# A change to a kernel

A Trainium2 kernel in raw Bass. Each change is traced through the code before it is run; then its result is given, and at the end why.

## The inputs

From the reference program:

~~~python
D_MODEL = 1024
BATCH = 1
SEQ = 1024
DEPTH = 2
DEC_BATCH = 8
DEC_SEQ = 4
PAST_LEN = 256
PAGE_SIZE = 128
N_A_LAYERS = DEPTH // 2
N_B_LAYERS = DEPTH - N_A_LAYERS
D_RNN = D_MODEL
N_RG_BLOCKS = 8
RG_BLOCK = D_RNN // N_RG_BLOCKS
RG_CONV_W = 4
RG_C = 8.0
HEAD_DIM = 64
N_HEADS = D_MODEL // (2 * HEAD_DIM)
D_K = N_HEADS * 2 * HEAD_DIM
D_V = N_HEADS * 2 * HEAD_DIM
ATTN_SCALE = HEAD_DIM ** -0.5
D_FF = 3 * D_MODEL
FFN_CONV_W = 3
N_BUCKETS = 32
MAX_DISTANCE = 128
Q_BLOCK = 128
EPS = 1e-6
NEG_INF = -1e30
kernel_name = 'yoco_rglru_diffattn_step'
~~~

The reference program's inputs, by name, type and shape:

~~~text
x_prompt: float32 [1, 1024, 1024]
x_sample: float32 [8, 4, 1024]
state_rglru_h: float32 [1, 8, 1024]
state_rglru_conv: float32 [1, 8, 3, 1024]
state_ffn_conv: float32 [2, 8, 2, 6144]
cache_k: float32 [20, 128, 8, 2, 64]
cache_v: float32 [20, 128, 8, 128]
page_table: int32 [8, 2]
rel_bias: float32 [32, 8]
norm_mix: float32 [2, 1024]
norm_ffn: float32 [2, 1024]
final_norm: float32 [1024]
rg_w_in: float32 [1, 1024, 2048]
rg_conv_w: float32 [1, 4, 1024]
rg_conv_b: float32 [1, 1024]
rg_w_a: float32 [1, 8, 128, 128]
rg_b_a: float32 [1, 1024]
rg_w_x: float32 [1, 8, 128, 128]
rg_b_x: float32 [1, 1024]
rg_lambda: float32 [1, 1024]
rg_w_out: float32 [1, 1024, 1024]
kv_norm: float32 [1024]
w_kv: float32 [1024, 2048]
attn_w_q: float32 [1, 1024, 1024]
lam_q1: float32 [1, 64]
lam_k1: float32 [1, 64]
lam_q2: float32 [1, 64]
lam_k2: float32 [1, 64]
attn_subln: float32 [1, 128]
attn_w_o: float32 [1, 1024, 1024]
ffn_w_up: float32 [2, 1024, 6144]
ffn_conv_w: float32 [2, 3, 6144]
ffn_conv_b: float32 [2, 6144]
ffn_w_down: float32 [2, 3072, 1024]
~~~

## The kernel

This version passes the check below. Parts that the changes do not touch are left out, as marked.

~~~python
from contextlib import ExitStack
import numpy as np
import concourse.bass as bass
from concourse import mybir
P = 128
D = 1024
KT = D // P
SEQ = 1024
NB, NS = 8, 4
TS = NB * NS
T = SEQ + TS
NCH = 3
CH = T // NCH
# ... lines 14 to 17 left out
NH = 8
HD = 64
DFF = 3072
FT = DFF // P
GROUPS = FT // 2
# ... lines 23 to 39 left out
F_ACCS = 12 * GROUPS
A_A = A_F0 + F_ACCS
A_O = A_A + 2
A_F1 = A_O + KT
# ... lines 44 to 57 left out
def accs_after():
# ... lines 59 to 69 left out
        return r
    out += ffn(A_F0)
    out += [A_A + 1, A_A + 2] + [None] * (3 * NH - 2)
    out += [A_O + o + 1 for o in range(KT)]
    return out + ffn(A_F1)
AFTER = accs_after()
assert len(AFTER) == NU
C_GMIX0, C_GFFN0, C_GKV, C_GMIX1, C_GFFN1, C_GOUT = (8 * i for i in range(6))
C_RGW = 48
C_RGB = C_RGW + RW * KT
C_BA = C_RGB + KT
C_BX = C_BA + KT
C_LAM = C_BX + KT
C_SUB = C_LAM + KT
C_FW = C_SUB + 1
NFC = (FW + 1) * 2 * FT
NCOL = C_FW + 2 * NFC
# ... lines 87 to 92 stand in the diff
TILES = (0, 7, 1, 6, 2, 5, 3, 4)
STEPS = NH * 8
LEAD = 24
FIRST = 28
RATE = 9
PRODUCTS = (3 * NH - 2) * NCH * KT
def tile_of(g):
    return TILES[g % 8]
def halves(g):
    return tile_of(g) // 4 + 1
def filled(g):
    return LEAD if g < 0 else FIRST if g == 0 else min(16 + RATE * (g + 1), PRODUCTS)
def portion(g):
    return (filled(g) - filled(g - 1)) // 3
def chunks_by(g, more):
    return (filled(g - 1) + more) // KT
def ring_order():
    order = []
    for g in range(STEPS + 3):
        h, t = divmod(g, 8)
        if 2 <= g < STEPS + 2:
            order += [("w", g - 2, b) for b in range(halves(g - 2))]
        if g < STEPS and t == 2:
            order += [("v", h, 0), ("v", h, 1), ("v", h, 2)]
        if g < STEPS and t in (0, 2, 4):
            order.append((("scores", "weights", "output")[t // 2], h))
        if g < STEPS and t == 5:
# ... lines 120 to 122 left out
        if g < STEPS and h and t >= 6:
            order.append(("ot", h - 1, t - 6))
        if g == STEPS - 1:
            order.append(("squares",))
    return order + [("ot", NH - 1, 0), ("ot", NH - 1, 1)]
EV = {e: n for n, e in enumerate(ring_order())}
def program(nc, I, O, S):
# ... lines 130 to 132 left out
    with ExitStack() as ctx:
        top = [(nc.sbuf_base + 63) // 64 * 64]
        def at(name, shape, dt, offset):
            assert offset + 4 * int(np.prod(shape[1:])) <= nc.sbuf_usable_end, name
            return nc.alloc_sbuf_tensor_at(name, shape, dt, offset=offset)
        def sb(name, shape, dt=F32):
            t = at(name, shape, dt, top[0])
            top[0] += (4 * int(np.prod(shape[1:])) + 31) // 32 * 32
            return t
        b0 = top[0]
        X = sb("x", [P, KT, T])
        a0 = top[0]
        Y = sb("y", [P, KT, T])
        n0 = top[0]
        XNH = sb("xn_hi", [P, KT, T], F32R)
        XNL = sb("xn_lo", [P, KT, T], F32R)
        n1 = top[0]
        w0 = top[0]
        WRAW = sb("w_raw", [P, 2, KT, P])
        WHI = sb("w_hi", [P, 2, KT, P], F32R)
        WLO = sb("w_lo", [P, 2, KT, P], F32R)
        w1 = top[0]
# ... lines 155 to 160 stand in the diff
        HBX = sb("half_b_x", [P, KT])
        SP2 = sb("softplus_twice", [P, KT])
        SPM = sb("softplus_minus_4", [P, KT])
        SPT = sb("softplus_tmp", [P, 4, KT])
        NLAM = sb("neg_lambda", [P, 4])
        SUBG = sb("subln_scaled", [P, 1])
        CROW = sb("sample_row_factor", [P, 1])
        T8 = sb("tmp8", [P, NB])
        RST = sb("rg_conv_state", [P, KT, NB, RW - 1])
        H0 = sb("rg_h_state", [P, KT, NB])
        RTAIL = sb("rg_conv_tails", [P, KT, NB + 1, RW - 1])
        HTAIL = sb("rg_h_tails", [P, KT, NB + 1])
        r0 = top[0]
        RINV = sb("inverse_rms", [P, T])
        l0 = top[0]
        LINEW = 1088
        Z = [sb(f"line{i}", [P, LINEW]) for i in range(7)]
        c0 = top[0]
        XC1 = sb("xc1", [P, LINEW])
        XCH = sb("xc_hi", [P, T], F32R)
        XCL = sb("xc_lo", [P, T], F32R)
        f0 = top[0]
        FST = sb("ffn_state", [P, 2 * FT, NB, FW - 1])
        FTAIL = sb("ffn_tails", [P, 2 * FT, NB + 1, FW - 1])
        GRAW = sb("gate_w_raw", [P, 2, 2, P])
        GHI = sb("gate_w_hi", [P, 2, 2, P], F32R)
        GLO = sb("gate_w_lo", [P, 2, 2, P], F32R)
        LAMV = at("lam_vectors", [P, 4, HD], F32, a0)
        LAMP = at("lam_products", [P, 2, HD], F32, a0 + 1024)
        TAB = at("bias_table", [BUCKETS + 1, NH], F32, a0 + 2048)
        HOT = at("one_hot", [BUCKETS + 1, LINE], F32, a0 + 4096)
        BLN = at("bias_line", [NH, LINE], F32, a0 + 4096 + 4 * LINE)
        HHI = at("h_hi", [P, 4, T], F32R, a0)
        HLO = at("h_lo", [P, 4, T], F32R, a0 + 16 * T)
        def region(lo, hi):
            o = [lo]
            def place(name, shape, dt=F32):
                t = at(name, shape, dt, o[0])
                o[0] += (4 * int(np.prod(shape[1:])) + 31) // 32 * 32
                assert o[0] <= hi, name
                return t
# ... lines 202 to 207 stand in the diff
                hi.append(place(f"{name}_high{p}", [P, SEQ], F32R))
                lo.append(place(f"{name}_low{p}", [P, SEQ], F32R))
        KC = xr("k_pages", [P, NB * NPG, PAGE])
        VC = xr("v_pages", [P, NB * NPG, P])
        RAW = [yr(f"raw{p}", [P, T]) for p in range(2)]
        V = [yr(f"v{p}", [P, KT, P]) for p in range(2)]
        PR0 = [zr(f"probs0_{p}", [P, 512 + 512 * (p % 2)]) for p in range(4)]
        PR1 = [zr(f"probs1_{p}", [P, 512 + 512 * p]) for p in range(2)]
        PR = (PR0, PR1)
        WTS = [zr(f"w_t{p}", [P, 512 + 512 * p]) for p in range(2)]
        OTB = zr("o_t_head", [P, SEQ])
        SPR = zr("sample_probs", [P, SCOLS])
        JUNK = zr("square_out", [P, P])
        BIAS = cr("bias_strip", [P, 2, SEQ])
        SBI = cr("sample_bias", [P, SCOLS + NS])
        PT = cr("pages", [1, NB * NPG], I32)
        SMK = cr("sample_mask", [P, TS + 2])
        QP = cr("q_padded", [P, 272])
        KS = cr("k_sample", [P, TS])
        VS = cr("v_sample", [P, P])
        OQ = fr("o_q", [P, 2, 8, P])
        OSM = fr("o_sample", [P, NH, TS])
        OSQ = fr("o_sample_sq", [P, NH, TS])
        SW = fr("sample_w_t", [P, NPG, TS])
        SWN = fr("sample_w_new_t", [P, TS])
        SOUT = fr("sample_out", [P, SBB, P])
        SC1 = fr("sample_c1", [P, NPG, TS])
        SCN = fr("sample_c1_new", [TS, TS])
# ... lines 236 to 240 left out
        PS = ctx.enter_context(nc.psum_tensor("psum", [P, 8, 512], F32))
        def sem(name):
            return ctx.enter_context(nc.semaphore(name))
        w_in = [sem("w_in0"), sem("w_in1")]
        w_hi, w_lo = sem("w_hi"), sem("w_lo")
        g_in = [sem("g_in0"), sem("g_in1")]
        g_hi, g_lo = sem("g_hi"), sem("g_lo")
        acc_done = sem("acc_done")
        acc_free = [sem("acc_free0"), sem("acc_free1")]
        sq_done, sum_done, sum_mm, root_done = (
            sem(n) for n in ("sq_done", "sum_done", "sum_mm", "root_done"))
        nhi_done, nlo_done, xn_free, yt_done = (
            sem(n) for n in ("nhi_done", "nlo_done", "xn_free", "yt_done"))
        x_in = [sem(f"x_in{k}") for k in range(KT)]
        c_in, lam_in, tab_in, rst_in, fst_in = (
            sem(n) for n in ("c_in", "lam_in", "tab_in", "rst_in", "fst_in"))
        pool_const, act_const, dve_const, scal_done = (
            sem(n) for n in ("pool_const", "act_const", "dve_const", "scal_done"))
        line_mm, line_read, row_out, line_out = (
            sem(n) for n in ("line_mm", "line_read", "row_out", "line_out"))
        rec_in = sem("rec_in")
        rec_state, rec_tap, rec_used, xc_ready, xch_ready, xcl_ready, gel_ready, s_ready, sqrt_ready, h_done, y_done = (
            sem(n) for n in ("rec_state", "rec_tap", "rec_used", "xc_ready", "xch_ready", "xcl_ready",
                             "gel_ready", "s_ready", "sqrt_ready", "h_done", "y_done"))
        FS = [{n: sem(f"{n}{i}") for n in ("u_state", "u_used", "tap_done", "vc_ready", "gc_ready", "gg_ready",
                                           "hf_ready", "hh_ready", "hl_ready", "tail_out")}
              for i in range(2)]
        x_out, x_back = sem("x_out"), sem("x_back")
        w_gain = sem("w_gain")
        chunk_done, raw_done = sem("chunk_done"), sem("raw_done")
        qkh_done, qkl_done = sem("qkh_done"), sem("qkl_done")
        q0_ready = sem("q0_ready")
        q_zero, qs_done, ks_done = sem("q_zero"), sem("qs_done"), sem("ks_done")
        kv_out = [sem("kv_out0"), sem("kv_out1")]
        ev_done, ev_free = sem("ev_done"), [sem("ev_free0"), sem("ev_free1")]
        bias_in = [sem("bias_in0"), sem("bias_in1")]
        s_done, ttr_done, e_done, wc_done = (
            sem(n) for n in ("s_done", "ttr_done", "e_done", "wc_done"))
        osq_done, var_done, std_done, on_done = (
            sem(n) for n in ("osq_done", "var_done", "std_done", "on_done"))
        o_out, o_back = sem("o_out"), [sem(f"o_back{h}") for h in range(NH - 2)]
        pages_in, kc_in, vc_in, sb_in = (sem(n) for n in ("pages_in", "kc_in", "vc_in", "sb_in"))
        mask_in, sb_ready, sexp_done, spn_done, sc1_done, sw_done = (
# ... lines 284 to 289 stand in the diff
        block = ctx.enter_context(nc.Block())
        def col(c, n=None):
            return COL[:, c:c + 1] if n is None else COL[:, bass.ds(n + c, 1)]
        XCS = (Z[0], XC1)
        def taps_line(n):
            return Z[2] if n else Z[6]
        def as_acc(line):
            return line.rearrange("p (c t) -> p c t", c=NCH)
        def acc(a):
            s = a % 2
            return PS[:, 3 * s:3 * s + 3, 0:CH]
        def tile(region, k, i=None, m=1):
            if i is None:
                return region[:, k, :]
            return region[:, bass.ds(i * m + k, 1), :].rearrange("p a t -> p (a t)")
        def samples(line, hist):
            return line[:, hist + SEQ:hist + SEQ + NB * (hist + NS)].rearrange(
                "p (b s) -> p b s", b=NB)
        def val(base, i=None, m=0):
# ... lines 309 to 311 left out
        def wait_read(eng, a, i=None, m=0):
            eng.wait_ge(acc_free[a % 2], val(a // 2 + 1, i, m // 2))
# ... lines 314 to 342 left out
        def _(sp):
# ... lines 344 to 379 left out
            def strip(h):
                line = S["line"][h:h + 1, P - 1:P - 1 + P * (LINE - 1)]
                sp.dma_start(BIAS[:, h % 2], line.rearrange("h (p m) -> p (h m)", m=LINE - 1)[:, 0:SEQ]
                             ).then_inc(bias_in[h % 2], 16)
            def sample_bias(h):
                for r in range(NS):
                    off = REL0 - PAST - r
                    sp.dma_start(SBI[r:P:NS, TS:SCOLS + NS],
# ... lines 388 to 434 left out
                sp.wait_ge(o_out, 16 * (h + 1))
                sp.dma_start(XNL[:, h, 0:SEQ].bitcast(F32), S["o"][:, h, :]).then_inc(o_back[h], 16)
            wait_event(sp, "output", NH - 1)
            sp.wait_ge(s_done, 16 * (NH - 1))
            sp.wait_ge(x_out, 16)
            sp.dma_start(X[:, :, :], S["x"]).then_inc(x_back, 16)
            pairs(U_O + 2, NU)
            for k in range(KT):
                sp.wait_ge(yt_done, k + 1)
                sp.dma_start(O["y"][:, k, :], Y[:, k, :]).then_inc(y_out, 16)
            sp.wait_ge(y_out, 16 * KT)
            sp.wait_ge(rg_out, 32)
            for s in range(2):
                sp.wait_ge(kv_out[s], outs_by(3 * NH - 2 + s))
                sp.wait_ge(FS[s]["tail_out"], 16)
        @block.gpsimd
        def _(pool):
            pool.memset(ONES[:, :], 1.0).then_inc(pool_const, 1)
            pool.memset(EPSC[:, :], EPS).then_inc(pool_const, 1)
            pool.memset(IDENT[:, :], 0.0).then_inc(pool_const, 1)
            pool.wait_ge(pool_const, 3)
            pool.affine_select(out=IDENT[:, :], in_=IDENT[:, :], compare_op=ALU.not_equal, fill=1.0,
                               base=0, pattern=[[-1, P]], channel_multiplier=1).then_inc(pool_const, 1)
            def split(u, used, i=None, m=0, stride=0):
                s = u % 2
                if used:
                    pool.wait_ge(acc_done, val(used, i, stride))
                pool.wait_ge(w_in[s], val(16 * (u // 2 + 1), i, 8 * m))
                pool.tensor_scalar(WHI[:, s], WRAW[:, s], 1.0, 0.0, ALU.mult, ALU.add
                                   ).then_inc(w_hi, 1)
                pool.wait_ge(w_hi, val(u + 1, i, m))
                pool.tensor_tensor(WLO[:, s], WRAW[:, s], WHI[:, s].bitcast(F32), ALU.subtract
                                   ).then_inc(w_lo, 1)
            def straight(lo, hi):
                for u in range(lo, hi):
                    split(u, AFTER[u - 2] if u >= 2 else 0)
            def turns(u0, m, n):
                stride = AFTER[u0 + m] - AFTER[u0]
                used = [AFTER[u0 + j - 2] for j in range(m)]
                assert m % 2 == 0 and all(AFTER[u0 + j + i * m - 2] == used[j] + i * stride
# ... lines 475 to 543 left out
        def _(pe):
            def product(s, k, a, hi, lo, start, stop, whi=WHI, wlo=WLO):
                for w, r, first, final in ((whi, hi, True, False), (wlo, hi, False, False),
                                           (whi, lo, False, True)):
                    for c in range(NCH):
                        last = pe.matmul(PS[:, 3 * (a % 2) + c, 0:CH], w[:, s, k, :],
                                         r[:, c * CH:(c + 1) * CH],
# ... lines 551 to 562 left out
            def norm_sum(r):
                if r:
                    pe.wait_ge(root_done, 2 * r)
# ... lines 566 to 568 left out
                pe.matmul(PS[:, 6, :], ONES[:, :], Z[2][:, 0:512], start=True, stop=True)
                pe.matmul(PS[:, 7, :], ONES[:, :], Z[2][:, 512:SEQ], start=True, stop=True)
                pe.matmul(PS[:, 2, CH:CH + TS], ONES[:, :], Z[2][:, SEQ:T], start=True, stop=True
                          ).then_inc(sum_mm, 1)
            def bias_line():
                pe.wait_ge(root_done, 2)
# ... lines 575 to 677 left out
            def fill(n):
                for j in range(pos[0], min(pos[0] + n, PRODUCTS)):
# ... lines 680 to 687 left out
                    s, cols = (U_A + m) % 2, slice(c * CH, (c + 1) * CH)
                    pe.matmul(PS[:, q % 2, 0:CH], WHI[:, s, k, :], XNH[:, k, cols],
                              start=(k == 0), stop=False)
                    pe.matmul(PS[:, q % 2, 0:CH], WLO[:, s, k, :], XNH[:, k, cols],
                              start=False, stop=False)
                    last = pe.matmul(PS[:, q % 2, 0:CH], WHI[:, s, k, :], XNL[:, k, cols],
# ... lines 694 to 701 left out
            def scores(g):
# ... lines 703 to 709 left out
                for b in range(0, n, 512):
                    w = min(512, n - b)
                    for j, (q, k) in enumerate(((QHI, KHI), (QLO, KHI), (QHI, KLO))):
                        for c in range(2):
                            rows = slice(c * HD, (c + 1) * HD)
                            last = pe.matmul(PS[:, 2 + 2 * c + b // 512, 0:w],
                                             q[p][rows, i * P:(i + 1) * P], k[p][rows, b:b + w],
# ... lines 717 to 737 left out
            def turn_values(h):
# ... lines 739 to 748 left out
                pe.transpose(PS[0:TS, z, 0:P], RAW[n % 2][:, SEQ:T], IDENT[:, :]).then_inc(ev_done, 1)
            def sample_scores(h):
# ... lines 751 to 754 left out
                for bb in range(SBB):
                    for j in range(SG):
                        b = SG * bb + j
                        pe.matmul(PS[32 * j:32 * (j + 1), z, 0:TS], QP[:, 32 * b:32 * (b + 1)], KS[:, :],
                                  start=(bb == 0), stop=(bb == SBB - 1))
                for bb in range(SBB):
                    for j in range(SG):
                        b = SG * bb + j
                        last = pe.matmul(PS[32 * j:32 * (j + 1), z, TS:SCOLS],
# ... lines 764 to 767 left out
            def sample_weights(h):
                pe.wait_ge(spn_done, h + 1)
                z = open_event("weights", h)
                pe.transpose(PS[0:TS, z, 0:P], SPR[:, 0:TS], IDENT[:, :])
                for g in range(NPG):
                    last = pe.transpose(PS[:, z, (g + 1) * P:(g + 2) * P],
                                        SPR[:, TS + g * P:TS + (g + 1) * P], IDENT[:, :])
# ... lines 775 to 801 left out
            def project(k, j, chunks):
# ... lines 803 to 805 left out
                for c in chunks:
                    cols = slice(c * CH, (c + 1) * CH)
                    z = 3 * j + c
                    pe.matmul(PS[:, z, 0:CH], WHI[:, j, k, :], XNH[:, k, cols],
                              start=(k == 0), stop=False)
                    pe.matmul(PS[:, z, 0:CH], WLO[:, j, k, :], XNH[:, k, cols],
                              start=False, stop=False)
                    last = pe.matmul(PS[:, z, 0:CH], WHI[:, j, k, :], XNL[:, k, cols],
# ... lines 814 to 817 left out
            for g in range(STEPS):
# ... lines 819 to 839 left out
                if g == STEPS - 4:
                    pe.wait_ge(raw_done, PRODUCTS // KT)
                if g >= STEPS - 4:
                    project(g - (STEPS - 4), 0, (0, 1))
            pe.wait_ge(sosq_done, 1)
            z = open_event("squares")
            pe.matmul(PS[:, z, 0:NH * TS], ONES[:, :], OSQ[:, :, :].rearrange("p h t -> p (h t)"),
                      start=True, stop=True).then_inc(ev_done, 1)
            project(4, 0, (0, 1))
            pe.wait_ge(ttr_done, 2 * STEPS)
            turn_weights(STEPS - 2)
            values(STEPS - 3)
            for k in range(3):
                project(k, 1, (0, 1))
            turn_weights(STEPS - 1)
            values(STEPS - 2)
# ... lines 856 to 858 left out
                project(5, j, (0, 1))
            values(STEPS - 1)
            pe.wait_ge(osl_done, 1)
            for k in range(6):
                project(k, 0, (2,))
            project(6, 0, range(NCH))
            turn_output(NH - 1, 0)
            turn_output(NH - 1, 1)
            for k in range(6):
                project(k, 1, (2,))
            project(7, 0, range(NCH))
            for k in range(6, NH):
                project(k, 1, range(NCH))
            for s in range(2, KT):
                unit(U_O + s, A_O + s, release=(s == KT - 1))
            wait_event_read(pe, "ot", NH - 1, 0)
            wait_event_read(pe, "ot", NH - 1, 1)
# ... lines 876 to 889 stand in the diff
            def square(r, k):
                if k >= 2:
                    act.wait_ge(sum_done, (KT - 1) * r + max(1, k - 2))
                act.activation(Z[k % 2][:, 0:T], X[:, k, :], ACT.Square).then_inc(sq_done, 1)
            def high(gain, k):
                act.activation(XNH[:, k, :], X[:, k, :], ACT.Copy, scale=col(gain + k)
                               ).then_inc(nhi_done, 1)
            def root(r):
                act.wait_ge(sum_mm, r + 1)
                act.activation(RINV[:, 0:SEQ].rearrange("p (b t) -> p b t", b=2), PS[:, 6:8, :],
                               ACT.Sqrt, bias=EPSC[:, :], scale=1.0 / D).then_inc(root_done, 1)
                act.activation(RINV[:, SEQ:T], PS[:, 2, CH:CH + TS], ACT.Sqrt, bias=EPSC[:, :],
                               scale=1.0 / D).then_inc(root_done, 1)
            def norm_after_units(r, a0, gain, released):
                for k in range(KT - 1):
                    wait_read(act, a0 + k)
                    square(r, k)
# ... lines 907 to 912 left out
                root(r)
            act.wait_ge(pool_const, 4)
            act.activation(CARRY[:, 10:11], EPSC[:, :], ACT.Copy)
            def raw(n):
                act.wait_ge(sum_done, KT - 1)
                wait_acc(act, acc_rec(n))
                act.activation(as_acc((Z[1], Z[3])[n][:, 0:T]), acc(acc_rec(n)), ACT.Copy
                               ).then_inc(acc_free[acc_rec(n) % 2], 1)
            def bias_line():
                act.wait_ge(line_mm, 1)
                act.activation(BLN[:, 0:SEQ].rearrange("h (c n) -> h c n", c=2), PS[0:NH, 6:8, :],
                               ACT.Copy, scale=-1.0).then_inc(line_read, 1)
# ... lines 925 to 927 left out
            def weights_high(u):
                act.wait_ge(w_in[u], 16)
                act.activation(WHI[:, u], WRAW[:, u], ACT.Copy).then_inc(w_hi, 1)
# ... lines 931 to 938 left out
            act.activation(SPT[:, 1], SPT[:, 0], ACT.Exp, scale=-1.0).then_inc(act_const, 1)
            root(0)
# ... lines 941 to 946 left out
            def tap(n):
                act.wait_ge(rec_used, n + 1)
                act.activation(samples(Z[4], RW - 1)[:, :, 0:RW - 1], RST[:, n], ACT.Copy
# ... lines 950 to 956 left out
                act.activation(taps_line(n)[:, 0:m], Z[4][:, 0:m], ACT.Identity, scale=col(C_RGW + n),
                               bias=col(C_RGB + n)).then_inc(rec_tap, 1)
            def xc_high(n):
# ... lines 960 to 962 left out
                act.activation(XCH[:, :], XCS[n % 2][:, 0:T], ACT.Copy).then_inc(xch_ready, 1)
# ... lines 964 to 967 left out
            def tanhs(n):
# ... lines 969 to 973 left out
                act.activation(as_acc(Z[6][:, 0:T]), acc(acc_diag(n)), ACT.Tanh, scale=0.5,
                               bias=HBA[:, n:n + 1]).then_inc(acc_free[acc_diag(n) % 2], 1)
                wait_acc(act, acc_diag(n) + 1)
                act.wait_ge(h_done, n + 1)
                act.activation(as_acc(Z[1][:, 0:T]), acc(acc_diag(n) + 1), ACT.Tanh, scale=0.5,
                               bias=HBX[:, n:n + 1]).then_inc(acc_free[(acc_diag(n) + 1) % 2], 1)
            def recurrence(n):
# ... lines 981 to 983 left out
                act.activation(Z[2][:, 0:T], Z[6][:, 0:T], ACT.Tanh, scale=SP2[:, n:n + 1],
                               bias=SP2[:, n:n + 1]).then_inc(s_ready, 1)
                act.activation(Z[3][:, 0:T], Z[6][:, 0:T], ACT.Exp, scale=SPM[:, n:n + 1],
                               bias=SPM[:, n:n + 1])
                act.wait_ge(s_ready, n + 1)
                act.activation(Z[2][:, 0:T], Z[2][:, 0:T], ACT.Sqrt).then_inc(sqrt_ready, 1)
            def y_high(k):
                act.wait_ge(y_done, k + 1)
                act.wait_ge(xn_free, k + 1) if k < KT - 1 else wait_acc(act, acc_gate(KT - 1))
                act.activation(XNH[:, k, :], Y[:, k, :], ACT.Copy).then_inc(nhi_done, 1)
# ... lines 994 to 1018 left out
            act.dma_start(S["line"].rearrange("h (p i) -> p h i", p=P),
# ... lines 1020 to 1022 left out
            def ffn(l, a0):
                q = FS[l]
                TMP = (Z[6], Z[3])
                def up(g, i=None):
                    for t in range(2):
                        f = 2 * g + t
                        for v in range(2):
# ... lines 1030 to 1035 left out
                            act.activation(samples(Z[4 + v], FW - 1)[:, :, 0:FW - 1], src, ACT.Copy
# ... lines 1037 to 1046 left out
                            act.activation(TMP[v][:, 0:m], Z[4 + v][:, 0:m], ACT.Identity,
                                           scale=w0, bias=wb).then_inc(q["tap_done"], 1)
# ... lines 1049 to 1054 left out
                        act.activation(HHI[:, f % 4, :], Z[2][:, 0:T], ACT.Copy
# ... lines 1056 to 1067 left out
            for k in range(KT):
                wait_read(act, down_acc(A_F0, GROUPS - 1, k))
                act.activation(XNH[:, k, :], X[:, k, :], ACT.Copy).then_inc(nhi_done, 1)
# ... lines 1071 to 1074 left out
            act.activation(as_acc(RAW[0][:, :]), acc(A_A), ACT.Copy).then_inc(acc_free[A_A % 2], 1)
            root(2)
            def high_qk(n):
# ... lines 1078 to 1083 left out
                act.activation((QHI, KHI)[k][h % 2][:, :], RAW[n % 2][:, 0:SEQ], ACT.Copy
                               ).then_inc(qkh_done, 1)
            def sample_queries(h):
# ... lines 1087 to 1090 left out
                for c in range(2):
                    q = slice(c * HD, (c + 1) * HD)
                    for bb in range(SBB):
                        o = bb * (P + NS) + 8 * c
                        new = RAW[3 * h % 2][q, SEQ + bb * SG * NS:SEQ + (bb + 1) * SG * NS]
                        last = act.activation(
                            QP[q, o:o + P].rearrange("p (j y) -> p j y", j=SG)[:, :, 0:NS],
                            new.rearrange("p (j s) -> p j s", j=SG), ACT.Copy)
                last.then_inc(qs_done, 1)
            def keys_out(h):
# ... lines 1101 to 1104 left out
                act.activation(KS[:, :], RAW[n % 2][:, SEQ:T], ACT.Copy).then_inc(ks_done, 1)
            def values_out(h):
# ... lines 1107 to 1109 left out
                for half in range(2):
                    wait_event(act, "v", h, half)
                    act.activation(V[h % 2][:, 4 * half:4 * half + 4, :].rearrange("p t e -> p (t e)"),
                                   PS[:, bank(("v", h, half)), :], ACT.Copy
# ... lines 1114 to 1117 left out
                act.activation(VS[0:TS, :], PS[0:TS, bank(("v", h, 2)), 0:P], ACT.Copy
                               ).then_inc(ev_free[EV["v", h, 2] % 2], 1)
            def weights_back(g):
                if g >= 2:
                    wait_event(act, "o", g - 2)
                n = (tile_of(g) + 1) * P
                for half in range(halves(g)):
                    e = ("w", g, half)
                    wait_event(act, *e)
                    lo, hi = 512 * half, min(n, 512 * half + 512)
                    act.activation(WTS[g % 2][:, lo:hi], PS[:, bank(e), 0:hi - lo], ACT.Copy
                                   ).then_inc(ev_free[EV[e] % 2], 1)
            def exponentials(g):
                h, i = g // 8, tile_of(g)
                for c in range(2):
                    act.wait_ge(ttr_done, 2 * g + c + 1)
                    pr = PR[c][g % (4 - 2 * c)][:, 0:(i + 1) * P]
                    act.activation(pr, pr, ACT.Exp, scale=-1.0, bias=MX[:, g % 4, c:c + 1],
                                   accum_out=SSUM[:, h % 2, c, i:i + 1]).then_inc(e_done, 1)
            def square_sum(g):
                h, i = g // 8, tile_of(g)
                wait_event_read(act, "o", g)
                if g:
                    act.wait_ge(osq_done, g)
                act.activation(JUNK[:, :], OQ[:, h % 2, i, :], ACT.Square,
                               accum_out=SQS[:, h % 2, i:i + 1]).then_inc(osq_done, 1)
            def deviation(h):
                act.wait_ge(var_done, h + 1)
                act.activation(SM[:, 2], SM[:, 1], ACT.Sqrt, scale=1.0 / P).then_inc(std_done, 1)
            def output_back(h, half):
# ... lines 1148 to 1151 left out
                act.activation(OTB[:, 512 * half:512 * (half + 1)], PS[:, bank(e), :], ACT.Copy,
                               scale=SUBG[:, :]).then_inc(ev_free[EV[e] % 2], 1)
# ... lines 1154 to 1157 left out
            def output_high(h, half):
                e = ("ot", h, half)
                wait_event(act, *e)
                act.activation(XNH[:, h, 512 * half:512 * (half + 1)], PS[:, bank(e), :], ACT.Copy,
                               scale=SUBG[:, :]).then_inc(nhi_done if half else oth_done, 1)
            def sample_exponentials(h):
                wait_event_read(act, "scores", h)
                act.activation(SPR[:, :], SPR[:, :], ACT.Exp, scale=-1.0, bias=SST[:, 0:1],
                               accum_out=SST[:, 1:2]).then_inc(sexp_done, 1)
            def sample_second(h):
# ... lines 1168 to 1171 left out
                for g in range(NPG + 1):
                    rows = TS if g == 0 else P
                    out = SCN[:, :] if g == 0 else SC1[:, g - 1, :]
                    act.activation(out.rearrange("p (j r) -> p j r", j=SG),
                                   PS[0:rows, bank(e), g * P:(g + 1) * P].rearrange(
                                       "p (j r) -> p j r", j=SG)[:, :, 8:16], ACT.Copy
                                   ).then_inc(sc1_done, 1)
            def sample_back(h):
# ... lines 1180 to 1183 left out
                act.activation(SOUT[:, :, :].rearrange("p b e -> p (b e)"), PS[:, bank(e), 0:SBB * P],
                               ACT.Copy).then_inc(ev_free[EV[e] % 2], 1)
            def high_o(h):
                act.wait_ge(o_back[h], 16)
                act.activation(XNH[:, h, 0:SEQ], XNL[:, h, 0:SEQ].bitcast(F32), ACT.Copy
# ... lines 1189 to 1193 left out
            for g in range(STEPS):
# ... lines 1195 to 1197 left out
                if g == STEPS - 1:
                    act.wait_ge(chunk_done, PRODUCTS // KT)
                    output_high(NH - 2, 0)
                if g >= STEPS - 5:
                    high_o(g - (STEPS - 5))
# ... lines 1203 to 1208 left out
                if g >= 2:
                    weights_back(g - 2)
                if t == 2:
                    values_out(h)
                exponentials(g)
                if t == 1:
                    sample_exponentials(h)
                if g >= 4:
                    square_sum(g - 4)
                if h and t == 4:
                    deviation(h - 1)
                if t == 4 and h + 1 < NH:
                    high_qk(3 * h + 3)
                    sample_queries(h + 1)
                if t == 6 and h + 1 < NH:
                    high_qk(3 * h + 4)
                    keys_out(h + 1)
                if g == STEPS - 1:
                    high_o(NH - 3)
                if g == STEPS - 2:
# ... lines 1229 to 1240 stand in the diff
                           ).then_inc(osh_done, 1)
            for g in range(STEPS - 3, STEPS):
                square_sum(g)
            deviation(NH - 1)
            for half in range(2):
                output_high(NH - 1, half)
            act.dma_start(FST[:, :, :, :], I["ffn_state"][1]).then_inc(fst_in, 16)
            norm_after_units(3, A_O, C_GFFN1, KT - 1)
            act.wait_ge(fst_in, 32)
            ffn(1, A_F1)
# ... lines 1251 to 1257 stand in the diff
            MUL, ADD, SUB = ALU.mult, ALU.add, ALU.subtract
            def conv_first(src, tmp, taps, bias, hist):
                n = SEQ + NB * (hist + NS)
                if bias is not None:
                    step(dve.tensor_scalar(tmp[:, 0:n], src[:, 0:n], taps[0], bias, MUL, ADD))
                for j in range(1, hist):
                    step(dve.scalar_tensor_tensor(tmp[:, 0:n], src[:, j:j + n], taps[j],
                                                  tmp[:, 0:n], MUL, ADD))
            def conv_last(src, tmp, dst, taps, hist, signal):
                dve.scalar_tensor_tensor(dst[:, 0:SEQ], src[:, hist:hist + SEQ], taps[hist],
                                         tmp[:, 0:SEQ], MUL, ADD)
                dve.scalar_tensor_tensor(dst[:, SEQ:T].rearrange("p (b s) -> p b s", b=NB),
                                         samples(src, hist)[:, :, hist:hist + NS], taps[hist],
                                         samples(tmp, hist)[:, :, 0:NS], MUL, ADD
                                         ).then_inc(signal, 1)
            def evac_line(a, line, hist, i=None, m=0):
                wait_acc(dve, a, i, m)
                b = 3 * (a % 2)
                c2, left = 2 * CH, SEQ - 2 * CH
                dve.tensor_tensor(line[:, hist:hist + c2].rearrange("p (c t) -> p c t", c=2),
                                  PS[:, b:b + 2, 0:CH],
                                  RINV[:, 0:c2].rearrange("p (c t) -> p c t", c=2), MUL)
                dve.tensor_tensor(line[:, hist + c2:hist + SEQ], PS[:, b + 2, 0:left],
                                  RINV[:, c2:SEQ], MUL)
                dve.tensor_tensor(samples(line, hist)[:, :, hist:hist + NS],
                                  PS[:, b + 2, left:CH].rearrange("p (b s) -> p b s", b=NB),
                                  RINV[:, SEQ:T].rearrange("p (b s) -> p b s", b=NB), MUL
                                  ).then_inc(acc_free[a % 2], 1)
            def evac(a, line, i=None, m=0):
                wait_acc(dve, a, i, m)
                dve.tensor_tensor(as_acc(line), acc(a), as_acc(RINV[:, :]), MUL
# ... lines 1289 to 1296 left out
            def low(m, gain, k):
                dve.wait_ge(nhi_done, KT * m + k + 1)
                dve.scalar_tensor_tensor(XNL[:, k, :], X[:, k, :], col(gain + k),
                                         XNH[:, k, :].bitcast(F32), MUL, SUB).then_inc(nlo_done, 1)
            def inverse(r):
                dve.wait_ge(root_done, 2 * r + 2)
                step(dve.reciprocal(RINV[:, :], RINV[:, :]))
            def low_plain(done, k):
                dve.wait_ge(nhi_done, done + k + 1)
                dve.tensor_tensor(XNL[:, k, :], X[:, k, :], XNH[:, k, :].bitcast(F32), SUB
                                  ).then_inc(nlo_done, 1)
            def add_to_x(a, k, i=None, m=0, tm=0):
                wait_acc(dve, a, i, m)
                x = X[:, k, :] if not tm else tile(X, k, i, tm)
                dve.tensor_tensor(as_acc(x), acc(a), as_acc(x), ADD).then_inc(acc_free[a % 2], 1)
            dve.memset(TAB[BUCKETS:BUCKETS + 1, :], NEG).then_inc(dve_const, 1)
            dve.memset(Z[4][:, 0:RW - 1], 0.0).then_inc(rec_used, 1)
# ... lines 1314 to 1319 stand in the diff
                                  ).then_inc(w_lo, 1)
            for k in range(KT):
                low(0, C_GMIX0, k)
                add_square(0, k)
                if k < 2:
                    weights_low(k)
            dve.wait_ge(lam_in, 16)
            for j in range(2):
                dve.tensor_tensor_reduce(LAMP[:, j], LAMV[:, 2 * j, :], LAMV[:, 2 * j + 1, :], 1.0,
                                         0.0, MUL, ADD, NLAM[:, j:j + 1]).then_inc(dve_const, 1)
            dve.tensor_scalar(HBA[:, :], COL[:, C_BA:C_BA + KT], 0.5, None, MUL)
            dve.tensor_scalar(HBX[:, :], COL[:, C_BX:C_BX + KT], 0.5, None, MUL)
            dve.tensor_scalar(SUBG[:, :], col(C_SUB), 1.0 - LAM_INIT, None, MUL)
            dve.wait_ge(act_const, 1)
            E, TT, W2, PP = SPT[:, 1], SPT[:, 2], SPT[:, 3], SPT[:, 0]
            step(dve.tensor_scalar(TT, E, 2.0, None, ADD))
            step(dve.reciprocal(TT, TT))
# ... lines 1337 to 1339 left out
            inverse(0)
# ... lines 1341 to 1354 left out
            def scaled_line(n):
                src = (TI, A_)[n]
                wait_read(dve, acc_rec(n))
                dve.tensor_tensor(REC[:, RW - 1:RW - 1 + SEQ], src[:, 0:SEQ], RINV[:, 0:SEQ], MUL)
                dve.tensor_tensor(samples(REC, RW - 1)[:, :, RW - 1:RW - 1 + NS],
                                  src[:, SEQ:T].rearrange("p (b s) -> p b s", b=NB),
                                  RINV[:, SEQ:T].rearrange("p (b s) -> p b s", b=NB), MUL
# ... lines 1362 to 1453 left out
            def norm_after_units(r, a0, m, gain):
# ... lines 1455 to 1462 left out
                inverse(r)
            norm_after_units(1, A_OUT, 2, C_GFFN0)
            def ffn(l, a0):
# ... lines 1466 to 1483 left out
                def tails(g, t, v, i):
                    c = v * FT + 2 * g + t
                    at_ = slice(c, c + 1) if i is None else bass.ds(i * 4 + c, 1)
# ... lines 1487 to 1554 left out
            step(dve.scalar_tensor_tensor(CROW[:, :], SMK[:, TS + 1:TS + 2], NLAM[:, 3:4],
                                          SMK[:, TS:TS + 1], MUL, ADD))
            inverse(2)
            wait_read(dve, A_A)
            dve.scalar_tensor_tensor(RAW[0][:, :], RAW[0][:, :], -HD ** -0.5, RINV[:, :], MUL, MUL
# ... lines 1560 to 1579 left out
            def evac_chunks(upto):
                for q in range(taken[0], upto):
                    m, c = divmod(q, NCH)
                    n = m + 2
                    cols = slice(c * CH, (c + 1) * CH)
# ... lines 1585 to 1587 left out
                    if n % 3 == 0:
                        dve.scalar_tensor_tensor(RAW[n % 2][:, cols], PS[:, q % 2, 0:CH], -HD ** -0.5,
                                                 RINV[:, cols], MUL, MUL).then_inc(raw_done, 1)
                    else:
                        dve.tensor_tensor(RAW[n % 2][:, cols], PS[:, q % 2, 0:CH], RINV[:, cols], MUL
# ... lines 1593 to 1597 left out
            def output_rows(g):
                h, i = g // 8, tile_of(g)
                wait_event(dve, "o", g)
                if g >= 16 and g % 8 == 0:
                    wait_event(dve, "ot", h - 2, 1)
                e = EV["o", g]
                dve.tensor_copy(OQ[:, h % 2, i, :], PS[:, 6 + e % 2, 0:P]).then_inc(ev_free[e % 2], 1)
# ... lines 1605 to 1621 left out
            def combine(g):
# ... lines 1623 to 1627 left out
                step(dve.reciprocal(SM[:, 3, 0:1], SSUM[:, h % 2, 1, i:i + 1]))
# ... lines 1629 to 1640 left out
            def scaled(h):
                dve.wait_ge(std_done, h + 1)
                step(dve.reciprocal(SM[:, 2], SM[:, 2]))
# ... lines 1644 to 1646 left out
            def sample_biases(h):
                dve.wait_ge(sb_in, 16 * NS * (h + 1))
                dve.tensor_tensor(SBI[:, 0:TS].rearrange("p (b s) -> p b s", b=NB),
                                  SBI[:, SCOLS:SCOLS + NS].unsqueeze(1).to_broadcast([P, NB, NS]),
                                  SMK[:, 0:TS].rearrange("p (b s) -> p b s", b=NB), ADD
# ... lines 1652 to 1662 left out
            def sample_normalized(h):
                dve.wait_ge(sexp_done, h + 1)
                step(dve.reciprocal(SST[:, 2:3], SST[:, 1:2]))
                dve.tensor_scalar(SPR[:, :], SPR[:, :], SST[:, 2:3], CROW[:, :], MUL, MUL
                                  ).then_inc(spn_done, 1)
            def sample_combined(h):
# ... lines 1669 to 1675 left out
                dve.tensor_tensor(SWN[0:TS, :].rearrange("p (j r) -> p j r", j=SG),
                                  PS[0:TS, z, 0:P].rearrange("p (j r) -> p j r", j=SG)[:, :, 0:8],
# ... lines 1678 to 1699 left out
            def output_low(h, half):
                e = EV["ot", h, half]
                cols = slice(512 * half, 512 * (half + 1))
# ... lines 1703 to 1710 left out
            for g in range(STEPS):
                h, t = divmod(g, 8)
                if g == STEPS - 1:
                    output_low(NH - 2, 0)
                if g >= 4:
                    output_rows(g - 4)
# ... lines 1717 to 1723 left out
                evac_chunks(chunks_by(g, portion(g)))
                if g:
                    combine(g - 1)
                if t == 0:
                    sample_biases(h)
                if t == 2:
                    sample_normalized(h)
                if h and t == 4:
                    variance(h - 1)
                if h and t == 5:
                    scaled(h - 1)
                if g == STEPS - 2:
                    wait_event_read(dve, "turned", NH - 1)
                    dve.memset(CARRY[:, 5:6], 0.0).then_inc(osm_done, 1)
                evac_chunks(chunks_by(g, 2 * portion(g)))
                if g >= STEPS - 5:
                    low_o(g - (STEPS - 5))
# ... lines 1741 to 1749 stand in the diff
            dve.wait_ge(osh_done, 1)
            dve.scalar_tensor_tensor(XNL[:, :, SEQ:T], OSM[:, :, :], SUBG[:, :],
                                     XNH[:, :, SEQ:T].bitcast(F32), MUL, SUB).then_inc(osl_done, 1)
            output_rows(STEPS - 2)
            output_rows(STEPS - 1)
            variance(NH - 1)
            scaled(NH - 1)
            for half in range(2):
                output_low(NH - 1, half)
            low_written(NH - 1)
            dve.wait_ge(x_back, 16)
            norm_after_units(3, A_O, 5, C_GFFN1)
            ffn(1, A_F1)
            for k in range(KT):
# ... lines 1764 to 1770 stand in the diff
_OUTPUTS = {
    "y": (P, KT, T), "rg_h": (P, KT, NB + 1), "rg_conv": (P, KT, NB + 1, RW - 1),
    "ffn_conv": (2, P, 2 * FT, NB + 1, FW - 1), "k": (P, KT, T), "v": (P, KT, T),
}
def _tiles(a, rest=()):
    a = np.asarray(a)
    return a.reshape(a.shape[0] // P, P, *a.shape[1:]).swapaxes(0, 1)
def _weight_units(w):
    k, n = w.shape
    return w.reshape(k // P, P, n // P, P).transpose(2, 1, 0, 3)
def _ffn_units(up, down):
    u = _weight_units(up)
    d = down.reshape(GROUPS, 2, P, 2, 4, P).transpose(0, 3, 2, 4, 1, 5).reshape(GROUPS, 2, P, KT, P)
    ups = [np.stack([u[f], u[FT + f]]) for f in range(FT)]
    parts = [ups[0], ups[1]]
    for g in range(GROUPS):
# ... lines 1787 to 1801 left out
def _sample_rows():
    p = np.arange(P)
    j, c, bb = p // 32, p // 8 % 4, p // 4 % 2
    own = (np.arange(TS) // NS)[None] == (SG * bb + j)[:, None]
    return np.concatenate([np.where(own, 0.0, -NEG), (c == 0)[:, None], (c == 1)[:, None]],
                          1).astype(np.float32)
def kernel(x_prompt, x_sample, state_rglru_h, state_rglru_conv, state_ffn_conv, cache_k, cache_v,
# ... lines 1809 to 1815 left out
    x = np.concatenate([f["x_prompt"].reshape(SEQ, D), f["x_sample"].reshape(TS, D)])
# ... lines 1817 to 1853 left out
    I = {k: nc.dram_tensor(f"in_{k}", v.shape, dt.from_np(v.dtype), kind="ExternalInput").ap()
         for k, v in inputs.items()}
    O = {k: nc.dram_tensor(f"out_{k}", s, dt.float32, kind="ExternalOutput").ap()
         for k, s in _OUTPUTS.items()}
    S = {k: nc.dram_tensor(f"scratch_{k}", s, dt.float32, kind="Internal").ap()
         for k, s in {"x": (P, KT, T), "row": (NH, LINE), "line": (NH, P * LINE),
# ... lines 1860 to 1863 left out
    def rows(a):
        return a.transpose(2, 1, 0).reshape(a.shape[2], -1)
    y, k, v = rows(out["y"]), rows(out["k"]), rows(out["v"])
    h = out["rg_h"].transpose(2, 1, 0).reshape(NB + 1, D)
    rc = out["rg_conv"].transpose(2, 3, 1, 0).reshape(NB + 1, RW - 1, D)
    fc = out["ffn_conv"].transpose(0, 3, 4, 2, 1).reshape(2, NB + 1, FW - 1, 2 * DFF)
    c = np.ascontiguousarray
    return (c(y[:SEQ].reshape(1, SEQ, D)), c(y[SEQ:].reshape(NB, NS, D)),
# ... lines 1872 to 1875 left out
~~~

## The check

Each version is built for the chip and then run in the instruction-level simulator with its race detector on. The run must end, and the outputs must be finite and agree with the reference within bounds. A version can fail by a data race, a semaphore race, a deadlock, NaN or inf, wrong values, a read of memory that it has not written, or a refusal by the build. The simulator fills memory that was never written with NaN and refuses most reads of bytes that still belong to an earlier tile. The race detector takes semaphore waits and drains, with what follows from them, as order. Queue order serves between TensorE's matmuls and transposes, except in the row-tile case below; on another engine it does not order a compute instruction's write after an earlier compute instruction's read, whatever the distance. It also counts as data races, when nothing orders them, two engines on one PSUM bank and 32-partition quadrant, reads included; two matmuls from different row tiles of one tiling mode into one bank and quadrant; and two Pool instructions in which different Q7 cores both read or both write the same 16 partitions, the cores being counted from each operand's start partition. A wait on an engine's compute instruction covers its earlier compute instructions. Most reads of SBUF or PSUM bytes last written under another tensor's name are refused, padding included.

## Change 1, to the kernel above

~~~diff
--- before.py
+++ after.py
@@ -87,6 +87,8 @@
 REL0 = SEQ - 1
 LINE = SEQ + P
 SG = 4
+QUARTERS = 4
+QT = SEQ // QUARTERS
 SBB = NB // SG
 NKEY = PAST + NS
 SCOLS = TS + PAST
@@ -155,6 +157,7 @@
         COL = sb("columns", [P, NCOL])
         ONES = sb("ones", [P, P])
         IDENT = sb("ident", [P, P])
+        PICK = sb("first_rows", [P, P])
         EPSC = sb("eps", [P, 1])
         CARRY = sb("carriers", [P, 11])
         HBA = sb("half_b_a", [P, KT])
@@ -202,6 +205,7 @@
             return place
         xr, yr = region(b0, a0), region(a0, n0)
         zr, cr, fr = region(l0, c0), region(c0, f0), region(f0, top[0])
+        RQ = at("roots_by_quarter", [P, QT + TS], F32, l0 + 3 * 4 * LINEW)
         QHI, QLO, KHI, KLO = ([] for _ in range(4))
         for p, place in enumerate((xr, yr)):
             for name, hi, lo in (("q", QHI, QLO), ("k", KHI, KLO)):
@@ -284,6 +288,8 @@
             sem(n) for n in ("mask_in", "sb_ready", "sexp_done", "spn_done", "sc1_done", "sw_done"))
         osm_done, sosq_done, son_done, osh_done, osl_done, oth_done = (
             sem(n) for n in ("osm_done", "sosq_done", "son_done", "osh_done", "osl_done", "oth_done"))
+        pick_set, quarter_ready, spread_mm, spread_read = (
+            sem(n) for n in ("pick_set", "quarter_ready", "spread_mm", "spread_read"))
         rg_out = sem("rg_out")
         y_out = sem("y_out")
         dve_step, act_step = sem("dve_step"), sem("act_step")
@@ -876,14 +882,24 @@
             ffn(1, U_F1, A_F1, 5 * KT, 3)
             pe.wait_ge(root_done, 8)
             wait_read(pe, A_F1 + F_ACCS - 2)
+            wait_read(pe, A_F1 + F_ACCS - 1)
             pe.wait_ge(sum_done, (KT - 1) * 5 - 1)
             for line, n, stop in ((Z[2], 5 * KT - 1, False), (Z[(KT - 1) % 2], 5 * KT, True)):
                 pe.wait_ge(sq_done, n)
-                pe.matmul(PS[:, 6, :], ONES[:, :], line[:, 0:512], start=not stop, stop=stop)
-                pe.matmul(PS[:, 7, :], ONES[:, :], line[:, 512:SEQ], start=not stop, stop=stop)
-                last = pe.matmul(PS[:, 2, CH:CH + TS], ONES[:, :], line[:, SEQ:T], start=not stop,
-                                 stop=stop)
+                for j in range(QUARTERS):
+                    pe.matmul(PS[32 * j:32 * (j + 1), 6, 0:QT], ONES[:, 0:32],
+                              line[:, QT * j:QT * (j + 1)], start=not stop, stop=stop)
+                for j in range(QUARTERS):
+                    last = pe.matmul(PS[32 * j:32 * (j + 1), 7, 0:TS], ONES[:, 0:32],
+                                     line[:, SEQ:T], start=not stop, stop=stop)
             last.then_inc(sum_mm, 1)
+            pe.wait_ge(pick_set, 1 + QUARTERS)
+            pe.wait_ge(quarter_ready, 1)
+            for j in range(QUARTERS):
+                rows = slice(32 * j, 32 * (j + 1))
+                pe.matmul(PS[:, j, 0:QT], PICK[rows, :], RQ[rows, 0:QT], start=True, stop=True)
+            pe.matmul(PS[:, 4, 0:TS], PICK[0:32, :], RQ[0:32, QT:QT + TS], start=True, stop=True
+                      ).then_inc(spread_mm, 1)
         @block.scalar
         def _(act):
             step = Steps(act, act_step)
@@ -1229,12 +1245,12 @@
                     act.wait_ge(osm_done, 1)
                     act.activation(OSQ[:, :, :], OSM[:, :, :], ACT.Square).then_inc(sosq_done, 1)
             output_high(NH - 2, 1)
-            weights_back(STEPS - 2)
-            square_sum(STEPS - 4)
             wait_event(act, "squares")
             act.activation(OSQ[:, :, :].rearrange("p h t -> p (h t)"),
                            PS[:, bank(("squares",)), 0:NH * TS], ACT.Sqrt,
                            scale=1.0 / P, bias=EPSC[:, :]).then_inc(ev_free[EV["squares",] % 2], 1)
+            weights_back(STEPS - 2)
+            square_sum(STEPS - 4)
             weights_back(STEPS - 1)
             act.wait_ge(son_done, 1)
             act.activation(XNH[:, :, SEQ:T], OSM[:, :, :], ACT.Copy, scale=SUBG[:, :]
@@ -1251,7 +1267,14 @@
             for k in range(KT):
                 wait_read(act, down_acc(A_F1, GROUPS - 1, k))
                 square(4, k)
-            root(4)
+            act.wait_ge(sum_mm, 5)
+            act.activation(RQ[:, 0:QT], PS[:, 6, 0:QT], ACT.Sqrt, bias=EPSC[:, :], scale=1.0 / D
+                           ).then_inc(root_done, 1)
+            act.activation(RQ[:, QT:QT + TS], PS[:, 7, 0:TS], ACT.Sqrt, bias=EPSC[:, :],
+                           scale=1.0 / D).then_inc(root_done, 1)
+            act.wait_ge(spread_mm, 1)
+            act.activation(RINV[:, 0:2 * QT].rearrange("p (b t) -> p b t", b=2), PS[:, 0:2, 0:QT],
+                           ACT.Copy).then_inc(spread_read, 1)
         @block.vector
         def _(dve):
             step = Steps(dve, dve_step)
@@ -1314,6 +1337,10 @@
             dve.memset(Z[5][:, 0:FW - 1], 0.0).then_inc(h_done, 1)
             dve.memset(CARRY[:, 0:1], 1.0).then_inc(dve_const, 1)
             dve.memset(BLN[:, SEQ:LINE], -NEG).then_inc(dve_const, 1)
+            dve.memset(PICK[:, :], 0.0).then_inc(pick_set, 1)
+            dve.wait_ge(pick_set, 1)
+            for j in range(QUARTERS):
+                dve.memset(PICK[32 * j:32 * j + 1, :], 1.0).then_inc(pick_set, 1)
             def weights_low(u):
                 dve.wait_ge(w_hi, u + 1)
                 dve.tensor_tensor(WLO[:, u], WRAW[:, u], WHI[:, u].bitcast(F32), SUB
@@ -1741,9 +1768,9 @@
             output_low(NH - 2, 1)
             output_rows(STEPS - 4)
             combine(STEPS - 1)
+            output_rows(STEPS - 3)
             low_o(NH - 3)
             low_written(NH - 2)
-            output_rows(STEPS - 3)
             wait_event_read(dve, "squares")
             step(dve.reciprocal(OSQ[:, :, :], OSQ[:, :, :]))
             dve.tensor_tensor(OSM[:, :, :], OSM[:, :, :], OSQ[:, :, :], MUL).then_inc(son_done, 1)
@@ -1764,7 +1791,13 @@
                 add_to_x(down_acc(A_F1, GROUPS - 1, k), k)
                 if k:
                     add_square(4, k - 1)
-            inverse(4)
+            dve.wait_ge(root_done, 10)
+            dve.reciprocal(RQ[:, :], RQ[:, :]).then_inc(quarter_ready, 1)
+            dve.wait_ge(spread_mm, 1)
+            dve.tensor_copy(RINV[:, 2 * QT:SEQ].rearrange("p (b t) -> p b t", b=2), PS[:, 2:4, 0:QT]
+                            ).then_inc(spread_read, 1)
+            dve.tensor_copy(RINV[:, SEQ:T], PS[:, 4, 0:TS]).then_inc(spread_read, 1)
+            dve.wait_ge(spread_read, 3)
             for k in range(KT):
                 dve.scalar_tensor_tensor(Y[:, k, :], X[:, k, :], col(C_GOUT + k), RINV[:, :],
                                          MUL, MUL).then_inc(yt_done, 1)
~~~

### Trace

**Step 1. Hunks in order.**
- Constants `QUARTERS = 4`, `QT = 256`.
- `PICK` [128,128] F32, 512 B added between `IDENT` and `EPSC`; later offsets shift by 512.
- `RQ` [128,288] F32 at `l0 + 3 * 4 * LINEW`.
- Semaphores `pick_set`, `quarter_ready`, `spread_mm`, `spread_read`.
- PE tail: one more `wait_read`; final sums go to banks 6 and 7 as column tiles; five spreading matmuls go to banks 0 to 4.
- ACT: the `squares` root moves ahead of `weights_back(STEPS - 2)` and `square_sum(STEPS - 4)`.
- ACT tail: two roots into `RQ`, one copy from banks 0 and 1 into `RINV`.
- DVE start: `PICK` is built.
- DVE: `output_rows(STEPS - 3)` moves ahead of `low_o(NH - 3)` and `low_written(NH - 2)`.
- DVE tail: reciprocal of `RQ`, copies from banks 2, 3 and 4, then `Y`.

**Step 2. Space.** The printed `sb` sizes add up as follows. Four [8,1056] tensors take 135168, weights 24576, `COL` 2016, `ONES`/`IDENT`/`PICK` 1536, the small ones through `HTAIL` 2656, `RINV` 4224, seven lines 30464, `XC1` 4352, `XCH`/`XCL` 8448, FFN tails 6528, and gates 6144. The total is 226112. Active size is 229376, so 3264 remain, less the unseen base. The earlier total, 225600, already exceeds 208 KiB and passed, so the usable end is not the figure with scratch removed. The left-out statistics tensors have 640 bytes of room in `fr`, since its 12672 hold 12032 printed bytes. The 512 bytes fit unless the base and end lie oddly. All shifts are multiples of 32.

**Step 3. `RQ` bytes: what lies there?** One line is 1088·4 = 4352 bytes, so the offset is the start of `Z[3]`, and `RQ` covers its first 288 columns. `Z[3]` is `TMP[1]` in `ffn`: ACT writes it, DVE steps and reads it. ACT writes `RQ` after `act.wait_ge(sum_mm, 5)`. PE raised that after `sum_done` 34 and after `acc_free` of the last two accumulators, which come from DVE behind every ffn convolution. A wait covers earlier DVE work, so the overwrite is ordered. Stale name: ACT writes columns 0:256 and 256:288 on 128 partitions, the whole tensor, before DVE reads it. No later `Z[3]` read is printed.

**Step 4. `PICK`.** Memset zero gives `pick_set` 1; DVE waits for 1, then writes rows 0, 32, 64, 96, giving 2 to 5. The increments beyond 1 are behind the wait, so only the first can meet it. PE waits for 5. Start partitions are quadrant starts with one row. Its bytes are outside the overlaid regions `xr`, `yr`, `zr`, `cr`, `fr`.

**Step 5. Final sums.** `sum_done` counts seven per earlier norm, 28, and the last loop reaches `add_square(4, 6)`. With the first square adding no count, which fits the `KT - 1` waits, that is 34, so `Z[2]` holds squares 0 to 6 and `Z[1]` square 7. The body of `add_square` is left out. For `Z[2]`, j=0 writes partitions 0:32 of bank 6 from columns 0:256, j=3 writes 96:128 from 768:1024; bank 7 gets the sample sum in every quadrant. Flags: can a start clear another group? The PSUM page says clearing goes by bank and written quadrant; every quadrant is started once with `Z[2]` and added to once with `Z[1]`. K is 128 throughout, so these are column tiles, not row tiles, and M=32 starts its quadrant. Banks 6 and 7 were last read by root 3, closed by `pe.wait_ge(root_done, 8)`.

**Step 6. ACT roots and DVE reciprocal.** Root counts are 8 after norm 3, then 9 and 10; DVE waits for 10, covering both writes. All 128 partitions of both banks are written. Reciprocal in place has unit overlap. `quarter_ready` 1 releases PE.

**Step 7. Spreading matmuls.** j=0: `PICK[0:32]`, `RQ[0:32,0:256]`, bank 0. j=2: rows 64:96, bank 2. j=3: rows 96:128, bank 3. Last: rows 0:32, samples, bank 4. Output element [m,t] is 1·RQ[32j,t] plus 31 zero products with finite values, so each quarter lands on all partitions. Do row tiles meet in a bank? Banks are 0, 1, 2, 3, 4, one each, so no. Row positions 0/32/64/96 are allowed, as the Trainium skill's TensorE page states for start partitions. Old data in banks 0 to 5: even and odd accumulators were read, closed by the waits on `F_ACCS - 2` and `F_ACCS - 1`; the added wait is the one on the odd accumulator, to which banks 3 and 4 belong. Does that added wait hang? DVE `add_to_x` for k=7 needs only the PE product issued earlier, so no. One increment on the last matmul covers the others; that page says matmuls finish in program order.

**Step 8. Evacuation.** ACT reads banks 0 and 1, DVE 2, 3, then 4; no bank is shared. `RINV` columns 0:512, 512:1024, 1024:1056 cover all 1056. Are earlier DVE reads of `RINV` ordered before DVE's own write? DVE waits on `spread_mm`, which follows `quarter_ready` on a later DVE instruction, so the loop through PE closes it; ACT's write is closed the same way. `spread_read` must reach 3, the sum of one ACT and two DVE increments, so nothing can stand in for another. `Y` overlays `HHI`/`HLO`, whose PE reads are before `sum_mm`. Values equal the former 1/root.

**Step 9. Ring order at the end.** Lines 120 to 122 are left out; taking one output event per step from g=3, the tail is w61 (two), o60, ot(6,1), squares, w62, o61, w63 (two), o62, o63, ot(7,0), ot(7,1). Same-bank predecessors are: squares after o60, w62 after ot(6,1), o61 after squares, w63a after w62, w63b after o61.

**Step 10. Does the reorder deadlock?** ACT `output_high(6,1)` lets DVE run `output_low(6,1)` and `output_rows(60)`, which frees o60. PE needs `sosq_done`, raised earlier on ACT, and makes squares; ACT's root reads it and frees the slot. PE runs `project(4, 0)`, whose low half is `low_o(4)` in the loop, then w62 and `values(61)`. DVE, now at `output_rows(61)`, gets its event with `weights_back(61)` done in the loop. Could PE want `low_o(5)` before o61? Head 5 is first projected after `values(STEPS - 2)`, so not in printed lines; lines 803 to 805 are left out. ACT `weights_back(62)` then frees w62, w63 proceeds after o61 is read, and DVE goes to `low_o(5)`, squares, `son_done`, which ACT awaits after `weights_back(63)`. No cycle.

**Step 11. Counts and data of the move.** `ev_free` on the squares bank gets squares, then o61. PE cannot open o61 before squares is freed, so DVE's later `wait_event_read(dve, "squares")` cannot be met by a wrong increment. `square_sum(60)` keeps its place among `square_sum` calls, so `osq_done` stays in order; its OQ tile is not rewritten until `scaled(NH - 1)`, behind `std_done`. `OSQ` is overwritten by ACT after the squares event, thus after PE's read.

**Step 12. Weighing.** Nothing printed fails. The riskiest new access is PE writing banks 0 to 4 over accumulators, closed by `wait_read(pe, A_F1 + F_ACCS - 1)` with its even partner; next is `RQ` over `Z[3]`, closed by `act.wait_ge(sum_mm, 5)`. Residual doubt lies in the row tile at partition 96 in the builder, the hidden waits of `project`, and space. The forecast is a pass.

Verdict before the run: it passes the check (chance of passing: 80 in 100).

### Result

The version passed the check. It also gave the right result on a Trainium2 chip.

## Why change 1 passed

A near version failed with a data race:

~~~text
RaceCondition: Serialization hazard (Pool instruction with Q7 core 0 writing SBUF partitions 32-47 then Pool instruction with Q7 core 2 writing SBUF partitions 32-47): the earlier instruction is Pool instruction #10 and engine Pool is only synchronized with Pool instructions through #8 when the current instruction issues; two Q7 cores both reading, or both writing, the same 16 SBUF partitions at the same time can corrupt data and hang the Pool engine (seen on trn2 hardware). Make the Pool engine wait for the earlier instruction's completion before it issues the current one.
Earlier instruction:
[cut]
~~~

From that version to this one:

~~~diff
--- before.py
+++ after.py
@@ -459,8 +459,4 @@
             pool.memset(EPSC[:, :], EPS).then_inc(pool_const, 1)
             pool.memset(IDENT[:, :], 0.0).then_inc(pool_const, 1)
-            pool.memset(PICK[:, :], 0.0).then_inc(pick_set, 1)
-            pool.wait_ge(pick_set, 1)
-            for j in range(QUARTERS):
-                pool.memset(PICK[32 * j:32 * j + 1, :], 1.0).then_inc(pick_set, 1)
             pool.wait_ge(pool_const, 3)
             pool.affine_select(out=IDENT[:, :], in_=IDENT[:, :], compare_op=ALU.not_equal, fill=1.0,
@@ -1342,4 +1338,8 @@
             dve.memset(CARRY[:, 0:1], 1.0).then_inc(dve_const, 1)
             dve.memset(BLN[:, SEQ:LINE], -NEG).then_inc(dve_const, 1)
+            dve.memset(PICK[:, :], 0.0).then_inc(pick_set, 1)
+            dve.wait_ge(pick_set, 1)
+            for j in range(QUARTERS):
+                dve.memset(PICK[32 * j:32 * j + 1, :], 1.0).then_inc(pick_set, 1)
             def weights_low(u):
                 dve.wait_ge(w_hi, u + 1)
~~~

The riskiest spot is the building of `PICK`: one-row writes at partitions 0, 32, 64 and 96 over a tile just written from partition 0. Here it runs on the Vector engine. `dve.wait_ge(pick_set, 1)` orders the zero fill before the four rows, and `pe.wait_ge(pick_set, 1 + QUARTERS)` orders all five writes before the matmuls.

The near version issued the same lines on Pool. By the message, Pool's cores are counted from the operand's start partition, so `pool.memset(PICK[32 * j:32 * j + 1, :], 1.0)` at j=1 makes core 0 write in 32-47. A following instruction that starts at partition 0 has core 2 writing 32-47. `pool.wait_ge(pick_set, 1)` covered only the zero fill. If that fill is #8, the row at 32 is #10, and the later one is likely the `affine_select` on `IDENT`, behind only `pool.wait_ge(pool_const, 3)`. The tensors differ; the shared partitions are the hazard. Moving the block to DVE leaves Pool with printed constant writes that all start at 0.

The other risks close too. The spreading matmuls use a different bank per row tile, and `wait_read(pe, A_F1 + F_ACCS - 1)` with its even partner frees banks 0 to 5.

The trace in hindsight. The forecast was right. 

Steps 4 and 7 decided it: `PICK` built in order and read only at `pick_set` 5, then one bank per row tile. Recounting gives 226112 bytes, 3264 below the active size, `sum_done` 34, and roots 9 and 10. Step 4 did not ask why the engine choice matters, which is what the near version shows.

Step 5 rested on the left-out body of `add_square`, step 9 on lines 120 to 122, step 10 on the hidden waits of `project`, step 11 on the left-out end of `scaled`, and step 2 on the unseen base and end. The pass settles the doubts about space, about a row tile at partition 96 in the builder, and about those waits; the chip run also gave the right result.

To carry over. When small constants are written at start partitions 32, 64 or 96, check which engine writes them: on Pool, each such write needs a completion wait or an explicit drain before another Pool instruction whose different core writes the same 16 partitions, even in another tensor.
